# A change to a kernel

A Trainium2 kernel in raw Bass. Each change is traced through the code before it is run; then its result is given, and at the end why.

## The inputs

From the reference program:

~~~python
D_MODEL = 1024
BATCH = 1
SEQ = 256
DEPTH = 2
CHUNK = 128
N_SGU_GROUPS = 8
SGU_WIDTH = D_MODEL
SGU_GROUP = SGU_WIDTH // N_SGU_GROUPS
DIFF_HEAD_DIM = 64
N_DIFF_HEADS = D_MODEL // (2 * DIFF_HEAD_DIM)
DIFF_QK_WIDTH = N_DIFF_HEADS * 2 * DIFF_HEAD_DIM
DIFF_V_WIDTH = N_DIFF_HEADS * 2 * DIFF_HEAD_DIM
Q_BLOCK = 128
ROPE_THETA = 10000.0
N_BRANCH = 2
IN_WIDTH = 2 * SGU_WIDTH + 2 * DIFF_QK_WIDTH + DIFF_V_WIDTH + N_BRANCH * D_MODEL
SPLITS = [SGU_WIDTH, 2 * SGU_WIDTH, 2 * SGU_WIDTH + DIFF_QK_WIDTH,
          2 * SGU_WIDTH + 2 * DIFF_QK_WIDTH,
          2 * SGU_WIDTH + 2 * DIFF_QK_WIDTH + DIFF_V_WIDTH]
D_FF = 2816
ALPHA = (2.0 * DEPTH) ** 0.25
BETA = (8.0 * DEPTH) ** -0.25
LN_EPS = 1e-5
CHUNK_2 = 64
HEAD_DIM = 64
NORM_EPS = 1e-6
D_RWKV = D_MODEL // 2
N_RWKV_HEADS = D_RWKV // HEAD_DIM
D_CONV = D_MODEL // 2
CONV_WIDTH = 31
LORA_DECAY = 64
LORA_ICLR = 64
LORA_GATE = 128
GN_EPS = 1e-5 * HEAD_DIM
CONV_LN_EPS = 1e-5
N_C_LAYERS = DEPTH // 2
def setup_inputs(seed=0):
    out = dict(first_inputs(seed))
    for name, value in second_inputs(seed + 1).items():
        if name != "x":
            out[name + "_2"] = value
    return out
def setup_inputs(seed=0):
    import zlib
    import numpy as np
    out = dict(_drawn_inputs(seed))
    spreads = {}
    factors = {'gate_b': 8.0,
     'sgu_ln_g': 8.0,
     'sgu_ln_b': 8.0,
     'sgu_b': 8.0,
     'diff_ln_g': 8.0,
     'a_lnx_g_2': 4.812,
     'a_lnx_b_2': 3.525,
     'b_ln_g_2': 3.396,
     'b_ln_b_2': 3.613,
     'c_q_norm_g_2': 7.673,
     'c_k_norm_g_2': 8.0}
    for name, (base, spread) in spreads.items():
        noise = np.random.default_rng([zlib.crc32(name.encode()), seed]).standard_normal(out[name].shape)
        drawn = base * np.exp(spread * noise) if base else spread * noise
        out[name] = __import__('jax').numpy.asarray(drawn.astype(out[name].dtype))
    for name, factor in factors.items():
        out[name] = (out[name] * factor).astype(out[name].dtype)
    return out
~~~

## The kernel

This version passes the check below. Parts that the changes do not touch are left out, as marked.

~~~python
import math
from contextlib import ExitStack, contextmanager
import numpy as np
import concourse.bass as bass
import concourse.mybir as mybir
P = 128
T = 256
TB = T // P
D = 1024
KT = D // P
FF = 2816
STEP = 256
STEPS = FF // STEP
DEPTH = 2
HALF = 512
SLOTS = 6
UNIT = 2048
# ... lines 18 to 22 left out
HD = 64
# ... lines 24 to 27 left out
RH = 8
LORA = 256
RW = 512
CONV = 31
# ... lines 32 to 39 left out
        self.engine, self.held, self.loops = engine, held, []
        self.seen = {n: 1 for n in STARTED}
    def so_far(self, name):
        v = self.seen.get(name, 0)
        for i, per_pass in self.loops:
            if per_pass.get(name, 0):
                v = i * per_pass[name] + v
        return v
    def count(self, name, k=1):
        self.seen[name] = self.seen.get(name, 0) + k
    def next(self, name, k=1):
        self.count(name, k)
        return self.so_far(name)
# ... lines 53 to 57 left out
        before = dict(self.seen)
# ... lines 59 to 80 left out
def program(nc, a, out):
# ... lines 82 to 84 left out
    X = mybir.AxisListType.X
# ... lines 86 to 94 left out
    wh = [sb(f"wh{s}", [P, UNIT], f32r)[:, :] for s in range(4)]
    wl = [sb(f"wl{s}", [P, UNIT], f32r)[:, :] for s in range(4)]
    xT_at = -(-nc.sbuf_base // 32) * 32
    xTh = sb("xTh", [P, KT, T], f32r)
    xTl = sb("xTl", [P, KT, T], f32r)
# ... lines 100 to 109 left out
    ident = sb("ident", [P, P])
# ... lines 111 to 117 left out
    bank = [ctx.enter_context(nc.psum_tensor(f"bank{i}", [P, HALF], f32)) for i in range(8)]
# ... lines 119 to 169 left out
    def new(*ns):
        names.extend(ns)
# ... lines 172 to 181 left out
    new("sq", "x_new", "done", "head_var", "head_rstd", "c_ld", "sel_ready", "fsq", "fabs", "fln", "cumT_ready", "eT1_tr", "eT1_ready")
    new("mu_ld", "ab_ld", "late_ld", "q_ready", "prev0_ld", "prev1_ld", "lmix", "lora_ready", "lora_tr", "loraT_ready", "ups_mm", "za_ready")
    new("sag_ready", "g_ready", "cum_mm", "exp_ready", "tot_mm", "tot_ready", "kk_ready", "kk_sq", "k_new", "ab_ready", "rk_ready")
# ... lines 185 to 191 stand in the diff
        return bass.AP(tensor=ap.tensor, offset=ap.offset, ap=[[0, P], [1, n]])
    kq, kp = part(0, TB, RW), part(1024, TB, RW)
    k_new = part(2048, TB, RW)
    mu_lora, mu_k = part(3072, LORA), part(3328, RW)
    g_t = part(3072, TB, RW)
    kk = part(4096, TB, RW)
    sig = part(5120, TB, RW)
    beta = part(6144, TB, RW)
    conv_o = part(7168, 4, T)
    rho = part(8192, TB, RW)
    kappa = part(9216, TB, RW)
    alpha = part(10240, TB, RW)
    convw_rows = part(10240, RW)
    r_t = part(11264, TB, RW)
    glu = part(11264, TB, RW)
    rv_t = part(12288, TB, RW)
    cgate = part(12288, TB, RW)
    iclr_base, mu_r = part(13312, RW), part(13824, RW)
    decay_base = part(14336, RW)
    convw = part(14848, 4, 32)
    conv_b = part(14336, RW)
# ... lines 213 to 219 stand in the diff
    y_sq = part(9216, TB, RW)
    yflat = y[:, :, :].rearrange("p b n -> p (b n)")
    def two(t):
# ... lines 223 to 229 left out
    lnx_g, lnx_b = lora_up, gate_up
    k_k, k_a = (nc.alloc_sbuf_tensor_at(f"row{j}", [P, RW], f32, offset=hT_at + 4 * RW * j)[:, :] for j in range(2))
    mu_v, r_k = k_k, k_a
    gflat = gains[:, :, :].rearrange("p a n -> p (a n)")
    pair_t, pair_m = gflat[:, 0:P], gflat[:, P:2 * P]
    merge_m = [pair_m] + [gflat[:, (2 + m) * P:(3 + m) * P] for m in range(6)]
    gram_m = gflat[:, 8 * P:10 * P].rearrange("p (w t) -> p w t", w=2)
    cum_in, cum_ex = gflat[:, 10 * P:11 * P], gflat[:, 11 * P:12 * P]
    tot_m = gflat[:, 12 * P:12 * P + 2]
    h_sum, h_rstd, bonus = (gflat[:, 1544 + 16 * j:1560 + 16 * j] for j in range(3))
# ... lines 240 to 249 stand in the diff
        return t.rearrange("p (h a) -> p h a", a=1).broadcast_to([P, RH, HD])
    def both(t):
        return t.rearrange("p (a n) -> p a n", a=1).broadcast_to([P, TB, t.shape[1]])
    def four(t):
        return t.rearrange("p (a n) -> p a n", a=1).broadcast_to([P, 4, P])
# ... lines 255 to 273 left out
    def _(sp):
# ... lines 275 to 282 left out
        def up_unit(w1, w3, j, s, h):
            dst = wf[s].rearrange("p (k n) -> p k n", k=4)
# ... lines 285 to 291 left out
        def half_panel(w, col, s, h):
            load(s, (wf[s].rearrange("p (k n) -> p k n", k=4), rows(w)[:, 4 * h:4 * h + 4, ds(col, HALF)]))
# ... lines 294 to 333 left out
        half_panel(wa, 0, 1, 0)
        half_panel(wa, 0, 2, 1)
        half_panel(wa, 2 * HALF, 3, 0)
# ... lines 337 to 344 stand in the diff
        ffn(w1[1, 0], w3[1, 0], w2[1, 0])
        wc = a["c_w_in_2"][0]
# ... lines 347 to 350 left out
        for col, pair in ((HALF, 0), (D + HALF, 1), (2 * D + HALF, 0), (3 * D, 0), (3 * D + HALF, 1)):
# ... lines 352 to 361 left out
    def _(pool):
# ... lines 363 to 421 left out
        for dst, src in ((mu_lora, bcast_row(mu[0:1, 1536:1792], LORA)), (mu_k, bcast_row(mu[0:1, RW:2 * RW], RW)),
                         (decay_base, bcast_row(a["a_decay_base_2"], RW))):
# ... lines 424 to 430 left out
        for dst, src in ((lora_up[0:64, :], a["a_decay_up_2"][0]),
                         (lora_up[64:128, :], a["a_iclr_up_2"][0])):
            pool.dma_start(dst, src).then_inc(SEM["ab_ld"], 16)
        pool.wait_ge(SEM["pool"], c.next("pool"))
        def shift(dst, src, got):
            pool.wait_ge(SEM["q_ready"], c.next("q_ready"))
            pool.dma_start(dst[1:P, :, :], src[0:P - 1, :, :]).then_inc(SEM[got], 16)
            pool.dma_start(dst[0:1, 1, :], src[P - 1:P, 0, :]).then_inc(SEM[got], 16)
        shift(lora_p, lora_q, "prev0_ld")
        for dst, src in ((gate_up, a["a_gate_up_2"][0]), (k_a, bcast_row(a["a_k_a_2"], RW)),
                         (iclr_base, bcast_row(a["a_iclr_base_2"], RW))):
            pool.dma_start(dst, src).then_inc(SEM["ab_ld"], 16)
        shift(kp, kq, "prev1_ld")
        for dst, src in ((convw_rows[0:31, :], a["b_conv_w_2"][0]), (convw_rows[31:32, :], a["b_conv_b_2"]),
                         (mu_r, bcast_row(mu[0:1, 0:RW], RW))):
            pool.dma_start(dst, src).then_inc(SEM["ab_ld"], 16)
        pool.wait_ge(SEM["kk_ready"], c.next("kk_ready"))
        pool.dma_start(mu_v, bcast_row(mu[0:1, 2 * RW:3 * RW], RW)).then_inc(SEM["late_ld"], 16)
# ... lines 449 to 451 left out
        for dst, src in ((r_k, bcast_row(a["a_r_k_2"].rearrange("o h n -> o (h n)"), RW)),
                         (conv_g, bcast_row(a["b_ln_g_2"], RW)), (conv_b, bcast_row(a["b_ln_b_2"], RW)),
# ... lines 454 to 479 stand in the diff
            if n:
# ... lines 481 to 486 stand in the diff
            power(h_rstd[:, 8 * b:8 * b + 8], h_sum[:, 8 * b:8 * b + 8], 8, "head_var", "head_rstd")
        pool.wait_ge(SEM["ya_ready"], c.next("ya_ready", TB))
# ... lines 489 to 494 left out
        for dst, src in loads:
            pool.dma_start(dst, src).then_inc(SEM["c_ld"], 16)
# ... lines 497 to 513 left out
    def _(act):
        c = Counts(act, SEM["held"])
        def prep(s, dmas=1):
            act.wait_ge(SEM[f"ld{s}"], c.next(f"ld{s}", 16 * dmas))
            act.wait_ge(SEM[f"used{s}"], c.so_far(f"used{s}"))
            c.count(f"used{s}")
            act.activation(wh[s], wf[s], ACT.Copy).then_inc(SEM[f"hi{s}"], 1)
        def take_x(b, banks=(6, 7)):
            for r in range(2):
                act.wait_ge(SEM["tr"], c.next("tr"))
                act.activation(xTh[:, 4 * r:4 * r + 4, b * P:(b + 1) * P],
                               bank[banks[r]][:, :].rearrange("p (k t) -> p k t", k=4), ACT.Copy).then_inc(SEM["xt_hi"], 1)
# ... lines 526 to 626 left out
        for dst, src in ((mhalf[:, :], a["c_mhalf"]), (cs, a["c_rope"]), (tri, a["c_tri"]), (laminit, a["c_laminit"]),
                         (negm_f, a["c_negm"]), (identb_f, a["c_identb"])):
# ... lines 629 to 742 left out
        def lora_out(b):
# ... lines 744 to 747 left out
            act.activation(g_t[:, b, :], bank[4][:, :], ACT.Copy).then_inc(SEM["g_ready"], 1)
# ... lines 749 to 752 left out
        ins.then_inc(SEM["gen0"], 1)
        lora_out(1)
        prep(3)
        for b in range(TB):
            act.wait_ge(SEM["cum_mm"], c.next("cum_mm"))
            act.activation(rho[:, b, :], bank[6 + b][:, :], ACT.Exp, scale=DECAY).then_inc(SEM["exp_ready"], 1)
            act.activation(kappa[:, b, :], bank[6 + b][:, :], ACT.Exp, scale=-DECAY).then_inc(SEM["exp_ready"], 1)
        for b in range(TB):
            act.wait_ge(SEM["cum_mm"], c.next("cum_mm"))
            act.activation(alpha[:, b, :], bank[4 + b][:, :], ACT.Exp, scale=DECAY).then_inc(SEM["exp_ready"], 1)
        prep(0)
        prep(1)
        for b in range(TB):
            act.wait_ge(SEM["glu_tr"], c.next("glu_tr"))
            act.activation(gluT[:, :, CONV - 1 + b * P:CONV - 1 + (b + 1) * P],
                           bank[6 + b][:, :].rearrange("p (c t) -> p c t", c=4), ACT.Copy).then_inc(SEM["gluT_ready"], 1)
# ... lines 769 to 824 stand in the diff
        ffn(RMS, (2, RMS))
        ffn(RMS, (1, RMS))
        into_mixer(RMS)
        def norm_in(s, at, half, squares=fsq):
            act.wait_ge(SEM[f"used{s}"], c.so_far(f"used{s}"))
# ... lines 830 to 833 left out
            for b in range(TB):
                act.activation(squares[b], y[:, b, half * HALF:(half + 1) * HALF], ACT.Square).then_inc(SEM["fsq"], 1)
        def take_heads(w, half, banks=(6, 7)):
# ... lines 837 to 841 left out
        def half_x(b, r, bk):
            act.wait_ge(SEM["tr"], c.next("tr"))
            act.activation(xTh[:, 4 * r:4 * r + 4, b * P:(b + 1) * P], bank[bk][:, :].rearrange("p (k t) -> p k t", k=4), ACT.Copy)\
               .then_inc(SEM["xt_hi"], 1)
# ... lines 846 to 921 left out
    def _(dve):
# ... lines 923 to 931 left out
        def settle(ins):
            ins.then_inc(SEM["dve"], 1)
            dve.wait_ge(SEM["dve"], c.next("dve"))
        def take_x(b, banks=(6, 7)):
            for r in range(2):
                dve.wait_ge(SEM["xt_hi"], c.next("xt_hi"))
                at = slice(4 * r, 4 * r + 4), slice(b * P, (b + 1) * P)
                dve.tensor_tensor(xTl[:, at[0], at[1]], bank[banks[r]][:, :].rearrange("p (k t) -> p k t", k=4),
                                  xTh[:, at[0], at[1]].bitcast(f32), ALU.subtract).then_inc(SEM["xt_ready"], 1)
# ... lines 941 to 1247 left out
        small_scale = 2.0 ** -40
# ... lines 1249 to 1257 left out
        def unmixed(dst, mu, at, s):
            dve.wait_ge(SEM[f"used{s}"], c.so_far(f"used{s}"))
            for b in range(TB):
                ins = dve.tensor_tensor(kq[:, b, :], bank[2 * b + at][:, :], mu, ALU.mult)
            ins.then_inc(SEM["q_ready"], 1)
            dve.wait_ge(SEM["q_ready"], c.next("q_ready"))
            for b in range(TB):
                ins = dve.tensor_tensor(dst[:, b, :], bank[2 * b + at][:, :], kq[:, b, :], ALU.subtract)
            ins.then_inc(SEM[f"gen{at}"], 1)
            dve.wait_ge(SEM[f"gen{at}"], c.so_far(f"gen{at}"))
        def mixed_in(dst, src, got):
            dve.wait_ge(SEM[got], c.next(got, 32))
            return dve.tensor_tensor(dst, dst, src, ALU.add)
# ... lines 1271 to 1305 left out
        dve.scalar_tensor_tensor(k_new, kq, 1.0, k_new, ALU.add, ALU.mult).then_inc(SEM["k_new"], 1)
        dve.tensor_tensor(beta, kk, beta, ALU.mult).then_inc(SEM["dve"], 1)
# ... lines 1308 to 1311 left out
        dve.tensor_tensor(kappa, k_new, kappa, ALU.mult).then_inc(SEM["ab_ready"], 1)
# ... lines 1313 to 1317 left out
        settle(mixed_in(r_t, kp, "prev0_ld"))
        dve.scalar_tensor_tensor(rho, r_t, small_scale, rho, ALU.mult, ALU.mult).then_inc(SEM["rk_ready"], 1)
# ... lines 1320 to 1336 stand in the diff
                   .then_inc(SEM["tap0"], 1)
            for ct in range(3):
                dve.wait_ge(SEM["dve"], c.so_far("dve") - 2)
                if j == 0:
                    ins = dve.tensor_scalar(conv_o[:, ct, :], gluT[:, ct, 0:T], convw[:, ct, 0:1], convw[:, ct, CONV:CONV + 1],
                                            ALU.mult, ALU.add)
                else:
                    ins = dve.scalar_tensor_tensor(conv_o[:, ct, :], gluT[:, ct, j:j + T], convw[:, ct, j:j + 1],
# ... lines 1345 to 1381 stand in the diff
            dve.memset(state[o * HD:(o + 1) * HD, :, (1 - o) * HD:(2 - o) * HD], 0.0)
        dve.wait_ge(SEM["s_mm"], c.next("s_mm"))
# ... lines 1384 to 1398 stand in the diff
            settle(dve.tensor_reduce(s, heads(y_sq[:, b, :]), X, ALU.add))
            dve.tensor_scalar(s, s, 1.0 / HD, GN_EPS, ALU.mult, ALU.add).then_inc(SEM["head_var"], 1)
        def gated_y(b):
# ... lines 1402 to 1405 left out
            dve.tensor_tensor(t, t, r_t[:, b, :], ALU.add).then_inc(SEM["ya_ready"], 1)
        def conv_stats(b):
            settle(dve.bn_stats(stats[:, 0, :], bank[6 + b][:, :]))
            c.hold()
# ... lines 1410 to 1417 stand in the diff
        for b in range(TB):
# ... lines 1419 to 1431 stand in the diff
        out_of_mixer(full)
        ffn(full, rms, 1.0)
        ffn(rms, rms, 1.0)
        into_mixer(rms)
        def head_squares(squares=fsq):
            for b in range(TB):
                dve.wait_ge(SEM["fsq"], c.next("fsq"))
                settle(dve.tensor_reduce(fss[:, b, :], squares[b].rearrange("p (h d) -> p h d", d=HD), X, ALU.add))
                dve.tensor_scalar(fss[:, b, :], fss[:, b, :], 1.0 / HD, RMS_EPS, ALU.mult, ALU.add).then_inc(SEM["head_var"], 1)
# ... lines 1441 to 1449 left out
        def half_x(b, r, bk):
            dve.wait_ge(SEM["xt_hi"], c.next("xt_hi"))
# ... lines 1452 to 1484 left out
        at = slice(0, KT * FOX)
# ... lines 1486 to 1566 left out
    def _(pe):
        c = Counts(pe, SEM["held"])
        def three(o, lh, ll, rh, rl, start, stop):
            pe.matmul(o, lh, rh, start=start, stop=False)
            pe.matmul(o, lh, rl, start=False, stop=False)
            return pe.matmul(o, ll, rh, start=False, stop=stop)
# ... lines 1573 to 1576 left out
        def unit(s, h, b, o, tiles=(0, 1, 2, 3)):
            if b == 0 and 0 in tiles:
                pe.wait_ge(SEM[f"lo{s}"], c.next(f"lo{s}"))
            for q in tiles:
                ins = tile(s, 4 * h + q, q, b, o)
            if b == TB - 1 and 3 in tiles:
                ins.then_inc(SEM[f"used{s}"], 1)
            return ins
        def whole_unit(s, h, outs):
            pe.wait_ge(SEM[f"lo{s}"], c.next(f"lo{s}"))
            for q in range(4):
                for b in range(TB):
                    ins = tile(s, 4 * h + q, q, b, outs[b])
            ins.then_inc(SEM[f"used{s}"], 1)
        def free(at, taken=True):
            pe.wait_ge(SEM[f"gen{at}"], c.so_far(f"gen{at}"))
            if taken:
                c.count(f"gen{at}")
        def outs(at):
            return [bank[2 * b + at][:, :] for b in range(TB)]
# ... lines 1597 to 1600 left out
        def x_in():
            pe.wait_ge(SEM["xt_ready"], c.next("xt_ready"))
        def turn(b, src, ready, banks=(6, 7)):
            if ready:
                pe.wait_ge(SEM[ready], c.next(ready))
            for r in range(2):
                for q in range(4):
                    k = 4 * r + q
                    ins = pe.transpose(bank[banks[r]][:, q * P:(q + 1) * P],
                                       src(b, k) if callable(src) else src[:, b, k * P:(k + 1) * P], ident[:, :])
                ins.then_inc(SEM["tr"], 1)
# ... lines 1612 to 1695 left out
        def last_blocks(src):
            for h in range(2):
                unit(h, h, 1, bank[2][:, :])
            unit(2, 0, 1, bank[3][:, :])
            turn(0, src, "x_ready")
            unit(3, 1, 1, bank[3][:, :])
# ... lines 1702 to 1712 left out
        for l in range(DEPTH):
# ... lines 1714 to 1767 left out
            def half_panel(p, b):
                for h in range(2):
                    ins = unit(2 * p + h, h, b, bank[2 * b + p][:, :])
                if b == 0:
                    ins.then_inc(SEM["pb"], 1)
# ... lines 1773 to 1871 left out
        for at, m in ((6, cum_in), (4, cum_ex)):
# ... lines 1873 to 1882 left out
            for b in range(TB):
                ins = pe.matmul(bank[4][:, q:q + 1], sig[:, b, q * P:(q + 1) * P], tot_m[:, b:b + 1], start=b == 0, stop=b == TB - 1)
# ... lines 1885 to 2028 stand in the diff
        def turn_heads(half, banks=(6, 7)):
            for b in range(TB):
# ... lines 2031 to 2037 left out
        def scores(h):
            q = h % 2
            for at, t, n in ((0, slice(0, P), P), (P, slice(P, T), T)):
                o = [bank[score_banks[q][m]][:, at:at + n] for m in range(2)]
                for m in range(2):
                    pair = selr[:, 2 * h + m, :]
# ... lines 2044 to 2141 left out
        for _ in range(2):
# ... lines 2143 to 2164 left out
    before, up_to = r[:, None] < r[None, :], r[:, None] <= r[None, :]
# ... lines 2166 to 2185 left out
def kernel(**inputs):
# ... lines 2187 to 2195 left out
    got = run_bass_kernel_spmd(nc, [{f"in_{n}": v for n, v in arrays.items()}], core_ids=[0])
    return got.results[0]["out"]
~~~

## The check

Each version is built for the chip and then run in the instruction-level simulator with its race detector on. The run must end, and the outputs must be finite and agree with the reference within bounds. A version can fail by a data race, a semaphore race, a deadlock, NaN or inf, wrong values, a read of memory that it has not written, or a refusal by the build. The simulator fills memory that was never written with NaN and refuses most reads of bytes that still belong to an earlier tile.

## Change 1, to the kernel above

~~~diff
--- before.py
+++ after.py
@@ -185,7 +185,7 @@
     new("cw_tr", "cw_ready", "glu_ready", "glu_tr", "gluT_ready", "conv_done", "convT", "conv_n", "yb_ready", "v_in")
     new("rows_tr", "rows_ready", "gram_mm", "gram_ready", "n_ready", "turned", "z_mm", "zp_ready", "d_mm", "d_ready", "dt_mm", "dt_ready")
     new("w_mm", "w_ready", "u_mm", "u_ready", "s_mm", "state_in", "y_mm", "yc_ready", "yc_sq", "ya_ready")
-    new("made", "tap", "tap0", "tap_in", "rk_made", "bonus_done", "post_made")
+    new("made", "v_out", "gram_cp", "gram_made", "d0_ready", "dt0_ready", "tap", "tap0", "tap_in", "rk_made", "bonus_done", "post_made")
     SEM = {n: ctx.enter_context(nc.semaphore(n)) for n in names}
     block = ctx.enter_context(nc.Block())
     def bcast_row(ap, n):
@@ -213,7 +213,7 @@
     k_grams = [part(at, 4, 2, P) for at in (0, 1024, 4096, 5120)]
     b_grams = [part(at, 4, P) for at in (10240, 10752, 8192, 8704)]
     w_s = part(13312, TB, RW)
-    tap_s = part(13312, 4, T)
+    tap_s = part(2048, 4, T)
     u_s = part(2048, TB, RW)
     y_rwkv = part(6144, TB, RW)
     y_conv = part(7168, TB, RW)
@@ -240,10 +240,12 @@
     tot_s = gflat[:, 1592:1596]
     state = yflat[:, 0:4 * P].rearrange("p (q n) -> p q n", q=4)
     N_t, D_t, DT_t, Z_t = ([wf[s][:, g * HALF:(g + 1) * HALF].rearrange("p (a t) -> p a t", a=4) for g in range(4)]
-                           for s in range(4))
+                           for s in (0, 3, 2, 1))
     rows_T = [nc.alloc_sbuf_tensor_at(f"rows_T{b}", [P, 4, 4, P], f32, offset=xT_at + 4 * KT * T * b) for b in range(TB)]
     ROW_A, ROW_R, ROW_B, ROW_K = range(4)
-    gram_bank = (1, 3, 0, 2)
+    start_bank, z_bank, fill_bank = (1, 3, 4, 5), (1, 3), (0, 2)
+    FILLS = [("key", u) for u in range(4)] + [("beta", g) for g in range(2)] + [("key", u) for u in range(4, 8)] + [("beta", g) for g in (2, 3)]
+    FIRST_FILL, FIRST_TAP = 3, 9
     def heads(t):
         return t.rearrange("p (h n) -> p h n", n=HD)
     def per_head(t):
@@ -337,8 +339,8 @@
         half_panel(wa, 2 * HALF, 1, 1)
         w_ab = a["ab_w_out_2"][0]
         half_panel(w_ab, 0, 0, 0)
-        for h in range(2):
-            half_panel(w_ab, HALF, 2 + h, h)
+        half_panel(w_ab, HALF, 2, 1)
+        half_panel(w_ab, HALF, 3, 0)
         half_panel(w_ab, 0, 1, 1)
         sp.wait_ge(SEM["y_mm"], c.next("y_mm", TB))
         ffn(w1[0, 1], w3[0, 1], w2[0, 1])
@@ -454,26 +456,29 @@
                          (lnx_g, bcast_row(a["a_lnx_g_2"], RW)), (lnx_b, bcast_row(a["a_lnx_b_2"], RW))):
             pool.dma_start(dst, src).then_inc(SEM["late_ld"], 16)
         shift(kp, kq, "prev0_ld")
-        shift(kp, kq, "prev1_ld")
         def product(dst, s0, s1, op=ALU.mult):
             pool.tensor_tensor(dst, s0, s1, op).then_inc(SEM["made"], 1)
             pool.wait_ge(SEM["made"], c.next("made"))
         pool.wait_ge(SEM["ab_ld"], c.next("ab_ld", 16 * 9))
         for g in range(4):
-            pool.wait_ge(SEM["gram_ready"], c.next("gram_ready"))
-            pool.tensor_tensor(N_t[g], N_t[g], four(ident[:, :]), ALU.add).then_inc(SEM["n_ready"], 1)
             pool.wait_ge(SEM["n_ready"], c.next("n_ready"))
-            pool.tensor_tensor(DT_t[g], N_t[g], four(pair_t), ALU.mult).then_inc(SEM["dt_ready"], 1)
+            pool.tensor_tensor(DT_t[g], N_t[g], four(pair_t), ALU.mult).then_inc(SEM["dt0_ready"], 1)
+        shift(kp, kq, "prev1_ld")
+        pool.wait_ge(SEM["v_out"], c.next("v_out"))
+        pool.wait_ge(SEM["prev1_ld"], c.next("prev1_ld", 64))
+        pool.tensor_tensor(rv_t, rv_t, kp, ALU.add).then_inc(SEM["v_in"], 1)
         pool.wait_ge(SEM["late_ld"], c.next("late_ld", 16 * 6))
         pool.wait_ge(SEM["rk_ready"], c.next("rk_ready"))
         product(r_t, r_t, k_new)
         pool.tensor_tensor(r_t, r_t, both(r_k), ALU.mult).then_inc(SEM["rk_made"], 1)
-        pool.wait_ge(SEM["bonus_done"], c.next("bonus_done"))
-        for b in range(TB):
-            product(heads(r_t[:, b, :]), heads(rv_t[:, b, :]), per_head(bonus[:, 8 * b:8 * b + 8]))
-        product(r_t, r_t, both(lnx_b), ALU.add)
-        product(r_t, r_t, g_t)
-        pool.tensor_tensor(g_t, g_t, both(lnx_g), ALU.mult).then_inc(SEM["post_made"], 1)
+        for kind, n in FILLS:
+            pool.wait_ge(SEM["gram_cp"], c.next("gram_cp"))
+            if kind == "key":
+                t = k_grams[n // 2][:, 2 * (n % 2):2 * (n % 2) + 2, :, :]
+                m = gram_m.rearrange("p (a w) t -> p a w t", a=1).broadcast_to([P, 2, 2, P])
+            else:
+                t, m = b_grams[n], four(gram_m[:, 1, :])
+            pool.tensor_tensor(t, t, m, ALU.mult).then_inc(SEM["gram_made"], 1)
         pool.wait_ge(SEM["tap0"], c.next("tap0"))
         for n in range(CONV - 1):
             pool.wait_ge(SEM["tap_in"], c.next("tap_in"))
@@ -481,6 +486,12 @@
                 pool.wait_ge(SEM["tap"], c.next("tap"))
             pool.tensor_tensor(conv_o[:, 3, :], conv_o[:, 3, :], tap_s[:, n % 4, :], ALU.add).then_inc(SEM["tap"], 1)
         c.count("tap")
+        pool.wait_ge(SEM["bonus_done"], c.next("bonus_done"))
+        for b in range(TB):
+            product(heads(r_t[:, b, :]), heads(rv_t[:, b, :]), per_head(bonus[:, 8 * b:8 * b + 8]))
+        product(r_t, r_t, both(lnx_b), ALU.add)
+        product(r_t, r_t, g_t)
+        pool.tensor_tensor(g_t, g_t, both(lnx_g), ALU.mult).then_inc(SEM["post_made"], 1)
         for b in range(TB):
             norm(b)
         for b in range(TB):
@@ -769,56 +780,82 @@
         act.wait_ge(SEM["tot_mm"], c.next("tot_mm"))
         act.activation(tot_s, bank[4][:, 0:4], ACT.Exp, scale=DECAY).then_inc(SEM["tot_ready"], 1)
         prep(2)
-        prep(3)
-        def take_rows(g, w):
+        def take_rows(g, w, bk):
             act.wait_ge(SEM["rows_tr"], c.next("rows_tr"))
             q = 2 * (g % 2)
             act.activation(rows_T[g // 2][:, q:q + 2, w:4:2, :],
-                           bank[4 + g][:, :].rearrange("p (q w t) -> p q w t", q=2, w=2), ACT.Copy).then_inc(SEM["rows_ready"], 1)
-        def copied(dst, g, at, got, to):
+                           bank[bk][:, :].rearrange("p (q w t) -> p q w t", q=2, w=2), ACT.Copy).then_inc(SEM["rows_ready"], 1)
+        def copied(dst, i, at, got, to):
             act.wait_ge(SEM[got], c.next(got))
-            act.activation(dst[g], bank[at + g % 2][:, :].rearrange("p (a t) -> p a t", a=4), ACT.Copy).then_inc(SEM[to], 1)
-        def taken(dst, b, bk, got, to):
-            act.wait_ge(SEM[got], c.next(got))
-            act.activation(dst[:, b, :], bank[bk][:, :], ACT.Copy).then_inc(SEM[to], 1)
-        for g in range(4):
-            take_rows(g, ROW_A)
-        prep(1)
-        for g in range(4):
-            take_rows(g, ROW_R)
+            act.activation(dst[i % 4], bank[at + i % 2][:, :].rearrange("p (a t) -> p a t", a=4), ACT.Copy).then_inc(SEM[to], 1)
+        def take_gram(f):
+            kind, n = FILLS[f]
+            act.wait_ge(SEM["gram_mm"], c.next("gram_mm"))
+            if kind == "key":
+                act.activation(k_grams[n // 2][:, 2 * (n % 2):2 * (n % 2) + 2, :, :],
+                               bank[fill_bank[f % 2]][:, :].rearrange("p (a w t) -> p a w t", a=2, w=2), ACT.Copy)\
+                   .then_inc(SEM["gram_cp"], 1)
+            else:
+                act.activation(b_grams[n], bank[fill_bank[f % 2]][:, :].rearrange("p (a t) -> p a t", a=4), ACT.Copy)\
+                   .then_inc(SEM["gram_cp"], 1)
         def tap(n):
             if n >= 4:
                 act.wait_ge(SEM["tap"], c.so_far("tap") + n - 3)
             act.activation(tap_s[:, n % 4, :], gluT[:, 3, n + 1:n + 1 + T], ACT.Copy, scale=convw[:, 3, n + 1:n + 2])\
                .then_inc(SEM["tap_in"], 1)
+        def taken(dst, b, bk, got, to):
+            act.wait_ge(SEM[got], c.next(got))
+            act.activation(dst[:, b, :], bank[bk][:, :], ACT.Copy).then_inc(SEM[to], 1)
+        for g in (0, 2):
+            take_rows(g, ROW_A, 4 + g)
+        prep(3)
+        for g in (1, 3):
+            take_rows(g, ROW_A, 4 + g)
+        for g in range(2):
+            take_rows(g, ROW_R, 6 + g)
+        prep(1)
+        for g in range(2, 4):
+            take_rows(g, ROW_R, 4 + g)
+        c.count("gram_mm", 4)
+        act.wait_ge(SEM["v_in"], c.next("v_in"))
+        act.wait_ge(SEM["rk_made"], c.next("rk_made"))
         n = 0
-        for m in range(1, 7):
-            for g in range(4):
-                if m < 6:
-                    copied(D_t, g, 4, "d_mm", "d_ready")
-                copied(DT_t, g, 6, "dt_mm", "dt_ready")
-                for _ in range(2 if g == 3 else 1):
+        for i in range(24):
+            if i < 20:
+                copied(D_t, i, 4, "d_mm", "d_ready")
+            copied(DT_t, i, 6, "dt_mm", "dt_ready")
+            if 0 <= i - FIRST_FILL < len(FILLS):
+                take_gram(i - FIRST_FILL)
+            if i == 17:
+                taken(w_s, 0, 0, "w_mm", "w_ready")
+            if i >= FIRST_TAP:
+                for _ in range(2):
                     tap(n)
                     n += 1
         act.wait_ge(SEM["tap"], c.next("tap", CONV - 1))
-        taken(w_s, 0, 4, "w_mm", "w_ready")
-        taken(u_s, 0, 5, "u_mm", "u_ready")
-        taken(w_s, 1, 1, "w_mm", "w_ready")
-        taken(u_s, 1, 3, "u_mm", "u_ready")
+        taken(u_s, 0, 4, "u_mm", "u_ready")
+        taken(w_s, 1, 2, "w_mm", "w_ready")
         def silu_conv(b):
             act.wait_ge(SEM["conv_n"], c.next("conv_n"))
             act.activation(y_conv[:, b, :], y_conv[:, b, :], ACT.Silu).then_inc(SEM["yb_ready"], 1)
         def y_squares(b):
             act.wait_ge(SEM["yc_ready"], c.next("yc_ready"))
             act.activation(y_sq[:, b, :], y_rwkv[:, b, :], ACT.Square).then_inc(SEM["yc_sq"], 1)
-        y_squares(0)
+        def out_x(b, r, bk):
+            act.wait_ge(SEM["tr"], c.next("tr"))
+            act.activation(xTh[:, 4 * r:4 * r + 4, b * P:(b + 1) * P], bank[bk][:, :].rearrange("p (k t) -> p k t", k=4), ACT.Copy)\
+               .then_inc(SEM["xt_hi"], 1)
         for b in range(TB):
             silu_conv(b)
+        taken(u_s, 1, 4, "u_mm", "u_ready")
+        y_squares(0)
+        out_x(0, 1, 6)
+        out_x(1, 1, 7)
         y_squares(1)
+        out_x(0, 0, 4)
+        out_x(1, 0, 5)
         c.count("gen1", 3)
         c.count("gen0", 3)
-        for b in range(TB):
-            take_x(b)
         prep(4, 2)
         prep(5, 2)
         out_of_mixer(RMS)
@@ -1320,17 +1357,12 @@
         low(2)
         low(3)
         dve.wait_ge(SEM["late_ld"], c.next("late_ld", 16 * 6))
-        c.count("gen0")
-        unmixed(rv_t, mu_v, 0, 1)
         def masked(dst, bk, mask, got, to):
             dve.wait_ge(SEM[got], c.next(got))
             dve.tensor_tensor(dst, bank[bk][:, :].rearrange("p (a t) -> p a t", a=4), four(mask), ALU.mult).then_inc(SEM[to], 1)
-        def key_grams(u):
-            dve.wait_ge(SEM["gram_mm"], c.next("gram_mm"))
-            dve.tensor_tensor(k_grams[u // 2][:, 2 * (u % 2):2 * (u % 2) + 2, :, :],
-                              bank[4 + u % 4][:, :].rearrange("p (a w t) -> p a w t", a=2, w=2),
-                              gram_m.rearrange("p (a w) t -> p a w t", a=1).broadcast_to([P, 2, 2, P]), ALU.mult)\
-               .then_inc(SEM["gram_ready"], 1)
+        def with_identity(g, behind):
+            dve.wait_ge(SEM["gram_ready"], c.so_far("gram_ready") + behind)
+            dve.tensor_tensor(N_t[g], N_t[g], four(ident[:, :]), ALU.add).then_inc(SEM["n_ready"], 1)
         def tap(j):
             if j == 0:
                 dve.tensor_scalar(conv_o[:, 3, :], gluT[:, 3, 0:T], convw[:, 3, 0:1], convw[:, 3, CONV:CONV + 1], ALU.mult, ALU.add)\
@@ -1345,37 +1377,31 @@
                                                    conv_o[:, ct, :], ALU.mult, ALU.add)
                 ins.then_inc(SEM["dve"], 1)
                 c.count("dve")
-        for g in range(2):
-            masked(N_t[g], gram_bank[g], gram_m[:, 0, :], "gram_mm", "gram_ready")
-        mixed_in(rv_t, kp, "prev1_ld").then_inc(SEM["v_in"], 1)
-        for g in range(2, 4):
-            masked(N_t[g], gram_bank[g], gram_m[:, 0, :], "gram_mm", "gram_ready")
+        for g in (0, 2):
+            for q in range(2):
+                masked(N_t[g + q], start_bank[g + q], gram_m[:, 0, :], "gram_mm", "gram_ready")
+            for q in range(2):
+                with_identity(g + q, q + 1)
+            c.count("gram_ready", 2)
+        c.count("gen0")
+        unmixed(rv_t, mu_v, 0, 1)
+        dve.sem_inc(SEM["v_out"], 1)
+        for g in range(4):
+            masked(D_t[g], start_bank[g], pair_m, "turned", "d0_ready")
         low(1)
-        dve.wait_ge(SEM["v_in"], c.next("v_in"))
         dve.wait_ge(SEM["cw_ready"], c.next("cw_ready"))
-        for u in range(4):
-            key_grams(u)
         dve.wait_ge(SEM["lo1"], c.so_far("lo1"))
-        for g in range(4):
-            masked(D_t[g], gram_bank[g], pair_m, "turned", "d_ready")
-        for u in range(4, 8):
-            key_grams(u)
-        tap(0)
-        for g in range(4):
-            masked(b_grams[g], 4 + g, gram_m[:, 1, :], "gram_mm", "gram_ready")
-        dve.wait_ge(SEM["rk_made"], c.next("rk_made"))
-        dve.tensor_reduce(bonus, r_t.rearrange("p b (h n) -> p (b h) n", n=HD), X, ALU.add).then_inc(SEM["bonus_done"], 1)
-        j = 1
-        for m in range(1, 7):
-            for g in range(4):
-                masked(Z_t[g], gram_bank[g], merge_m[m], "z_mm", "zp_ready")
-                for _ in range(2 if g % 2 and m < 5 else 1):
-                    if j < CONV:
-                        tap(j)
-                        j += 1
-        while j < CONV:
-            tap(j)
-            j += 1
+        j = 0
+        for i in range(24):
+            masked(Z_t[i % 4], z_bank[i % 2], merge_m[i // 4 + 1], "z_mm", "zp_ready")
+            if i == 6:
+                dve.wait_ge(SEM["rk_made"], c.next("rk_made"))
+                dve.tensor_reduce(bonus, r_t.rearrange("p b (h n) -> p (b h) n", n=HD), X, ALU.add).then_inc(SEM["bonus_done"], 1)
+            for _ in range(2 if i % 2 and i > 3 else 1):
+                if j < CONV:
+                    tap(j)
+                    j += 1
+        assert j == CONV
         dve.wait_ge(SEM["dve"], c.so_far("dve"))
         dve.sem_inc(SEM["conv_done"], 1)
         for o in range(2):
@@ -1384,15 +1410,15 @@
         dve.wait_ge(SEM["tot_ready"], c.next("tot_ready"))
         for o in range(2):
             f = slice(o * HD, (o + 1) * HD)
-            ins = dve.scalar_tensor_tensor(state[f, :, f], bank[4][f, 0:256].rearrange("p (q n) -> p q n", q=4), 1.0 / small_scale,
+            ins = dve.scalar_tensor_tensor(state[f, :, f], bank[5][f, 0:256].rearrange("p (q n) -> p q n", q=4), 1.0 / small_scale,
                                            tot_s[f, :].rearrange("p (q a) -> p q a", a=1).broadcast_to([HD, 4, HD]), ALU.mult, ALU.mult)
         ins.then_inc(SEM["state_in"], 1)
         def centred(b):
             dve.wait_ge(SEM["y_mm"], c.next("y_mm"))
-            s = h_sum[:, 8 * b:8 * b + 8]
-            settle(dve.tensor_reduce(s, heads(bank[2 * b][:, :]), X, ALU.add))
+            s, o = h_sum[:, 8 * b:8 * b + 8], bank[3 * b][:, :]
+            settle(dve.tensor_reduce(s, heads(o), X, ALU.add))
             settle(dve.tensor_scalar(s, s, -1.0 / HD, None, ALU.mult))
-            dve.tensor_tensor(heads(y_rwkv[:, b, :]), heads(bank[2 * b][:, :]), per_head(s), ALU.add).then_inc(SEM["yc_ready"], 1)
+            dve.tensor_tensor(heads(y_rwkv[:, b, :]), heads(o), per_head(s), ALU.add).then_inc(SEM["yc_ready"], 1)
         def spread(b):
             dve.wait_ge(SEM["yc_sq"], c.next("yc_sq"))
             s = h_sum[:, 8 * b:8 * b + 8]
@@ -1410,8 +1436,12 @@
             settle(dve.bn_aggr(mv[:, b, :], stats[:, 0, :]))
             dve.tensor_scalar(ve[:, b:b + 1], mv[:, b, 1:2], LN_EPS, None, ALU.add).then_inc(SEM["var"], 1)
             settle(dve.scalar_tensor_tensor(y_conv[:, b, :], bank[6 + b][:, :], mv[:, b, 0:1], conv_g, ALU.subtract, ALU.mult))
+        def out_x(b, r, bk):
+            dve.wait_ge(SEM["xt_hi"], c.next("xt_hi"))
+            at = slice(4 * r, 4 * r + 4), slice(b * P, (b + 1) * P)
+            dve.tensor_tensor(xTl[:, at[0], at[1]], bank[bk][:, :].rearrange("p (k t) -> p k t", k=4),
+                              xTh[:, at[0], at[1]].bitcast(f32), ALU.subtract).then_inc(SEM["xt_ready"], 1)
         dve.wait_ge(SEM["post_made"], c.next("post_made"))
-        centred(0)
         dve.wait_ge(SEM["convT"], c.next("convT", TB))
         for b in range(TB):
             conv_stats(b)
@@ -1419,13 +1449,16 @@
             dve.wait_ge(SEM["rstd"], c.next("rstd"))
             dve.scalar_tensor_tensor(y_conv[:, b, :], y_conv[:, b, :], rstd[:, b:b + 1], conv_b, ALU.mult, ALU.add)\
                .then_inc(SEM["conv_n"], 1)
+        centred(0)
+        out_x(0, 1, 6)
+        out_x(1, 1, 7)
         spread(0)
+        centred(1)
         gated_y(0)
-        centred(1)
         spread(1)
+        out_x(0, 0, 4)
         gated_y(1)
-        for b in range(TB):
-            take_x(b)
+        out_x(1, 0, 5)
         low(4)
         low(5)
         full = RmsNorm(1.0)
@@ -1885,144 +1918,186 @@
         ins.then_inc(SEM["tot_mm"], 1)
         free(0)
         whole_unit(3, 0, outs(0))
-        whole_unit(1, 1, outs(0))
         pe.wait_ge(SEM["gluT_ready"], c.next("gluT_ready", TB))
         pe.wait_ge(SEM["tot_ready"], c.next("tot_ready"))
-        def turn_rows(g, pair):
+        def turn_rows(g, pair, bk):
             for i in range(2):
                 q = 2 * (g % 2) + i
                 for w, t in enumerate(pair):
-                    ins = pe.transpose(bank[4 + g][:, (2 * i + w) * P:(2 * i + w + 1) * P], t[:, g // 2, q * P:(q + 1) * P],
-                                       ident[:, :])
+                    ins = pe.transpose(bank[bk][:, (2 * i + w) * P:(2 * i + w + 1) * P], t[:, g // 2, q * P:(q + 1) * P], ident[:, :])
             ins.then_inc(SEM["rows_tr"], 1)
         def row(b, h, w):
             return rows_T[b][(h % 2) * HD:(h % 2 + 1) * HD, h // 2, w, :]
         def tokens(t, b, h):
             return t[:, b, h * HD:(h + 1) * HD]
         pe.wait_ge(SEM["ab_ready"], c.next("ab_ready"))
-        for g in range(4):
-            turn_rows(g, (alpha, beta))
+        for g in (0, 2):
+            turn_rows(g, (alpha, beta), 4 + g)
+        whole_unit(1, 1, outs(0))
+        for g in (1, 3):
+            turn_rows(g, (alpha, beta), 4 + g)
         pe.wait_ge(SEM["gen1"], c.so_far("gen1"))
-        def gram_pairs(b, banks, w):
+        for b in range(TB):
+            pe.wait_ge(SEM["rows_ready"], c.next("rows_ready", 3 - 2 * b))
             for q in range(4):
                 for o in range(2):
-                    ins = pe.matmul(bank[banks[2 * b + o]][:, q * P:(q + 1) * P], row(b, 2 * q + o, ROW_B), row(b, 2 * q + o, w),
-                                    start=True, stop=True)
+                    ins = pe.matmul(bank[start_bank[2 * b + o]][:, q * P:(q + 1) * P], row(b, 2 * q + o, ROW_B),
+                                    row(b, 2 * q + o, ROW_A), start=True, stop=True)
                     if q == 3:
                         ins.then_inc(SEM["gram_mm"], 1)
-        for b in range(TB):
-            pe.wait_ge(SEM["rows_ready"], c.next("rows_ready", 2))
-            if b:
-                pe.wait_ge(SEM["gen0"], c.so_far("gen0"))
-            gram_pairs(b, gram_bank, ROW_A)
         pe.wait_ge(SEM["rk_ready"], c.next("rk_ready"))
-        for g in range(4):
-            turn_rows(g, (rho, kappa))
-        pe.wait_ge(SEM["rows_ready"], c.next("rows_ready", 4))
-        def key_grams(u):
-            b = u // 4
-            for i in range(2):
-                h = u // 2 % 2 + 4 * (u % 2) + 2 * i
-                f = slice(u // 2 % 2 * HD, (u // 2 % 2 + 1) * HD)
-                ins = pe.matmul(bank[4 + u % 4][:, i * 2 * P:(i + 1) * 2 * P], row(b, h, ROW_K),
-                                rows_T[b][f, h // 2, ROW_A:ROW_R + 1, :], start=True, stop=True)
-            ins.then_inc(SEM["gram_mm"], 1)
-        for u in range(4):
-            key_grams(u)
+        for g in range(2):
+            turn_rows(g, (rho, kappa), 6 + g)
         for g in range(4):
             pe.wait_ge(SEM["n_ready"], c.next("n_ready"))
             for i in range(4):
-                ins = pe.transpose(bank[gram_bank[g]][:, i * P:(i + 1) * P], N_t[g][:, i, :], ident[:, :])
+                ins = pe.transpose(bank[start_bank[g]][:, i * P:(i + 1) * P], N_t[g][:, i, :], ident[:, :])
             ins.then_inc(SEM["turned"], 1)
-        c.count("gram_ready", 4)
-        for u in range(4, 8):
-            pe.wait_ge(SEM["gram_ready"], c.next("gram_ready"))
-            key_grams(u)
-        for b in range(TB):
-            pe.wait_ge(SEM["gram_ready"], c.next("gram_ready", 2))
-            gram_pairs(b, range(4, 8), ROW_R)
+        for g in range(2, 4):
+            pe.wait_ge(SEM["rows_ready"], c.next("rows_ready"))
+            turn_rows(g, (rho, kappa), 4 + g)
+        pe.wait_ge(SEM["gen0"], c.so_far("gen0"))
+        def fill(f):
+            kind, n = FILLS[f]
+            if f > 1:
+                pe.wait_ge(SEM["gram_cp"], c.next("gram_cp"))
+            o = bank[fill_bank[f % 2]]
+            if kind == "key":
+                b, par = n // 4, n // 2 % 2
+                for i in range(2):
+                    ins = pe.matmul(o[:, i * 2 * P:(i + 1) * 2 * P], row(b, par + 4 * (n % 2) + 2 * i, ROW_K),
+                                    rows_T[b][par * HD:(par + 1) * HD, 2 * (n % 2) + i, ROW_A:ROW_R + 1, :], start=True, stop=True)
+            else:
+                for q in range(4):
+                    h = 2 * q + n % 2
+                    ins = pe.matmul(o[:, q * P:(q + 1) * P], row(n // 2, h, ROW_B), row(n // 2, h, ROW_R), start=True, stop=True)
+            ins.then_inc(SEM["gram_mm"], 1)
         def four_products(bk, left, right, to):
             for i in range(4):
                 ins = pe.matmul(bank[bk][:, i * P:(i + 1) * P], left[:, i, :], right[:, i, :], start=True, stop=True)
             ins.then_inc(SEM[to], 1)
-        pe.wait_ge(SEM["dt_ready"], c.next("dt_ready", 4))
-        for m in range(1, 7):
-            for g in range(4):
-                pe.wait_ge(SEM["d_ready"], c.next("d_ready"))
-                four_products(gram_bank[g], N_t[g], D_t[g], "z_mm")
-            if m == 1:
-                pe.wait_ge(SEM["gram_ready"], c.next("gram_ready", 4))
-            for g in range(4):
-                pe.wait_ge(SEM["zp_ready"], c.next("zp_ready"))
-                pe.wait_ge(SEM["dt_ready"], c.so_far("dt_ready") + max(0, g - 1))
-                if m < 6:
-                    pe.wait_ge(SEM["d_ready"], c.so_far("d_ready") + max(0, g - 1))
-                    four_products(4 + g % 2, DT_t[g], Z_t[g], "d_mm")
-                four_products(6 + g % 2, Z_t[g], DT_t[g], "dt_mm")
-            c.count("dt_ready", 4)
-        def state_in(b, bk, q, w):
-            pe.matmul(bank[bk][:, q * P:(q + 1) * P], rows_T[b][:, q, w, :], state[:, q, :], start=True, stop=False)
-        def first_w(b, bk):
-            for h in range(RH):
-                if b and h % 2 == 0:
-                    state_in(b, bk, h // 2, ROW_A)
-                ins = pe.matmul(bank[bk][:, h * HD:(h + 1) * HD], k_grams[2 * b + h % 2][:, h // 2, 0, :], tokens(rv_t, b, h),
-                                start=not b, stop=not b or h % 2 == 1)
-            ins.then_inc(SEM["w_mm"], 1)
+        def z_products(i):
+            if i < 4:
+                pe.wait_ge(SEM["d0_ready"], c.next("d0_ready"))
+            else:
+                pe.wait_ge(SEM["d_ready"], c.so_far("d_ready") + i - 3)
+            if i > 1:
+                pe.wait_ge(SEM["zp_ready"], c.so_far("zp_ready") + i - 1)
+            four_products(z_bank[i % 2], N_t[i % 4], D_t[i % 4], "z_mm")
+        def merge_products(i):
+            g = i % 4
+            pe.wait_ge(SEM["zp_ready"], c.so_far("zp_ready") + i + 1)
+            if i < 4:
+                pe.wait_ge(SEM["dt0_ready"], c.next("dt0_ready"))
+            if i > 1:
+                pe.wait_ge(SEM["dt_ready"], c.so_far("dt_ready") + i - 1)
+            if i < 20:
+                if i > 1:
+                    pe.wait_ge(SEM["d_ready"], c.so_far("d_ready") + i - 1)
+                four_products(4 + g % 2, DT_t[g], Z_t[g], "d_mm")
+            four_products(6 + g % 2, Z_t[g], DT_t[g], "dt_mm")
+        def key_values(b, bk, w, start, stop, heads_=range(RH)):
+            for h in heads_:
+                ins = pe.matmul(bank[bk][:, h * HD:(h + 1) * HD], k_grams[2 * b + h % 2][:, h // 2, w, :], tokens(rv_t, b, h),
+                                start=start and h == 0, stop=stop and h == RH - 1)
+            return ins
+        def state_in(bk, w, stop):
+            for q in range(4):
+                ins = pe.matmul(bank[bk][:, q * P:(q + 1) * P], rows_T[1][:, q, w, :], state[:, q, :], start=False,
+                                stop=stop and q == 3)
+            return ins
         def solved(b, bk):
             pe.wait_ge(SEM["w_ready"], c.next("w_ready"))
             for h in range(RH):
                 ins = pe.matmul(bank[bk][:, h * HD:(h + 1) * HD], DT_t[2 * b + h % 2][:, h // 2, :], tokens(w_s, b, h),
                                 start=True, stop=True)
             ins.then_inc(SEM["u_mm"], 1)
-        def outputs_of(b, bk):
+        def updates_out(b, bk):
             for h in range(RH):
-                o = bank[bk][:, h * HD:(h + 1) * HD]
-                if b and h % 2 == 0:
-                    state_in(b, bk, h // 2, ROW_R)
-                pe.matmul(o, k_grams[2 * b + h % 2][:, h // 2, 1, :], tokens(rv_t, b, h), start=not b, stop=False)
-                ins = pe.matmul(o, b_grams[2 * b + h % 2][:, h // 2, :], tokens(u_s, b, h), start=False,
-                                stop=not b or h % 2 == 1)
+                ins = pe.matmul(bank[bk][:, h * HD:(h + 1) * HD], b_grams[2 * b + h % 2][:, h // 2, :], tokens(u_s, b, h),
+                                start=False, stop=h == RH - 1)
             ins.then_inc(SEM["y_mm"], 1)
-        pe.wait_ge(SEM["v_in"], c.next("v_in"))
-        first_w(0, 4)
-        pe.wait_ge(SEM["dt_ready"], c.so_far("dt_ready"))
-        solved(0, 5)
+        def state_of(left, right, start, stop):
+            for h in range(RH):
+                o = bank[5][(h % 2) * HD:(h % 2 + 1) * HD, (h // 2) * HD:(h // 2 + 1) * HD]
+                ins = pe.matmul(o, tokens(left, 0, h), tokens(right, 0, h), start=start and h < 2, stop=stop and h > RH - 3)
+            return ins
+        for i in range(24):
+            z_products(i)
+            if i > 1:
+                merge_products(i - 2)
+            if 0 <= i - 2 - FIRST_FILL < len(FILLS):
+                fill(i - 2 - FIRST_FILL)
+            if i == 18:
+                pe.wait_ge(SEM["gram_cp"], c.next("gram_cp", 2))
+                pe.wait_ge(SEM["gram_made"], c.next("gram_made", len(FILLS)))
+                pe.wait_ge(SEM["v_in"], c.next("v_in"))
+                key_values(0, 0, 0, True, True).then_inc(SEM["w_mm"], 1)
+            if i == 20:
+                key_values(1, 2, 0, True, False)
+            if i == 22:
+                pe.wait_ge(SEM["w_ready"], c.so_far("w_ready") + 1)
+                key_values(0, 0, 1, True, False)
+        pe.wait_ge(SEM["d_ready"], c.next("d_ready", 20))
+        state_of(kappa, rv_t, True, False)
+        merge_products(22)
+        pe.wait_ge(SEM["dt_ready"], c.so_far("dt_ready") + 22)
+        solved(0, 4)
+        merge_products(23)
         pe.wait_ge(SEM["u_ready"], c.next("u_ready"))
-        for h in range(RH):
-            o = bank[4][(h % 2) * HD:(h % 2 + 1) * HD, (h // 2) * HD:(h // 2 + 1) * HD]
-            pe.matmul(o, tokens(kappa, 0, h), tokens(rv_t, 0, h), start=True, stop=False)
-            ins = pe.matmul(o, tokens(beta, 0, h), tokens(u_s, 0, h), start=False, stop=True)
-        ins.then_inc(SEM["s_mm"], 1)
-        outputs_of(0, 0)
+        state_of(beta, u_s, False, True).then_inc(SEM["s_mm"], 1)
+        updates_out(0, 0)
+        pe.wait_ge(SEM["zp_ready"], c.next("zp_ready", 24))
+        key_values(1, 3, 1, True, False)
+        pe.wait_ge(SEM["state_in"], c.next("state_in"))
+        state_in(2, ROW_A, True).then_inc(SEM["w_mm"], 1)
+        state_in(3, ROW_R, False)
+        pe.wait_ge(SEM["dt_ready"], c.next("dt_ready", 24))
         pe.wait_ge(SEM["conv_done"], c.next("conv_done"))
         pe.wait_ge(SEM["tap"], c.next("tap", CONV - 1))
         for b in range(TB):
             for ct in range(4):
                 ins = pe.transpose(bank[6 + b][:, ct * P:(ct + 1) * P], conv_o[:, ct, b * P:(b + 1) * P], ident[:, :])
             ins.then_inc(SEM["convT"], 1)
-        pe.wait_ge(SEM["state_in"], c.next("state_in"))
-        first_w(1, 1)
-        solved(1, 3)
+        solved(1, 4)
         pe.wait_ge(SEM["u_ready"], c.next("u_ready"))
-        outputs_of(1, 2)
-        pe.wait_ge(SEM["yb_ready"], c.next("yb_ready", TB))
-        def second_exit(src, ready):
-            turn(0, src, ready)
-            for _ in range(2):
-                x_in()
-            free(0, False)
-            for h in range(2):
-                unit(h, h, 0, bank[0][:, :])
-            turn(1, src, ready)
-            free(1, False)
-            for h in range(2):
-                ins = unit(2 + h, h, 0, bank[1][:, :])
-            ins.then_inc(SEM["half"], 1)
-            for _ in range(2):
-                x_in()
-            last_blocks(y)
-        second_exit(lambda b, k: (y_rwkv if k < 4 else y_conv)[:, b, (k % 4) * P:(k % 4 + 1) * P], "ya_ready")
+        updates_out(1, 3)
+        def turn_half(src, bk):
+            for q in range(4):
+                ins = pe.transpose(bank[bk][:, q * P:(q + 1) * P], src[:, q * P:(q + 1) * P], ident[:, :])
+            ins.then_inc(SEM["tr"], 1)
+        def part_unit(s, h, b, bk, start, stop):
+            if b == 0:
+                pe.wait_ge(SEM[f"lo{s}"], c.next(f"lo{s}"))
+            t = slice(b * P, (b + 1) * P)
+            for q in range(4):
+                k = 4 * h + q
+                r = slice(q * HALF, (q + 1) * HALF)
+                ins = three(bank[bk][:, :], xTh[:, k, t], xTl[:, k, t], wh[s][:, r], wl[s][:, r], start and q == 0, stop and q == 3)
+            if b:
+                ins.then_inc(SEM[f"used{s}"], 1)
+            return ins
+        for b in range(TB):
+            pe.wait_ge(SEM["yb_ready"], c.next("yb_ready"))
+            turn_half(y_conv[:, b, :], 6 + b)
+        pe.wait_ge(SEM["ya_ready"], c.next("ya_ready"))
+        turn_half(y_rwkv[:, 0, :], 4)
+        x_in()
+        part_unit(1, 1, 0, 0, True, False)
+        part_unit(2, 1, 0, 1, True, False)
+        x_in()
+        x_in()
+        part_unit(0, 0, 0, 0, False, True)
+        part_unit(3, 0, 0, 1, False, True).then_inc(SEM["half"], 1)
+        part_unit(1, 1, 1, 2, True, False)
+        pe.wait_ge(SEM["yc_ready"], c.next("yc_ready", TB))
+        pe.wait_ge(SEM["ya_ready"], c.next("ya_ready"))
+        turn_half(y_rwkv[:, 1, :], 5)
+        part_unit(2, 1, 1, 3, True, False)
+        x_in()
+        part_unit(0, 0, 1, 2, False, True)
+        turn(0, y, "x_ready")
+        part_unit(3, 0, 1, 3, False, True)
         ffn(y, "x_ready", y)
         ffn(y, "x_ready", y)
         into_mixer(y)
~~~

### Trace

1. The hunks, in diff order.
 - Names: adds `v_out`, `gram_cp`, `gram_made`, `d0_ready`, `dt0_ready`.
 - `tap_s` moves from 13312 to 2048, over `k_new` and `u_s`.
 - N, D, DT, Z now lie in `wf` 0, 3, 2, 1. New `start_bank`, `z_bank`, `fill_bank`, `FILLS`, `FIRST_FILL` 3, `FIRST_TAP` 9.
 - SP: `w_ab` HALF units go h1 to slot 2 and h0 to slot 3.
 - Pool: no identity add; `dt0_ready`, the `rv_t` add, a masking loop over `FILLS`, then the taps, then the bonus products.
 - ACT: row copies reordered; gram copies, taps and `w_s` inside a 24-trip loop; `out_x` replaces `take_x`.
 - DVE: N masking before `unmixed(rv_t)`; 24 Z masks with taps; state from bank 5; `y` from banks 0 and 3; `out_x`.
 - PE: row turns, start grams, pipelined merges, fills, split accumulations, split exit units.

2. `tap_s` over `k_new`. The last readers of `k_new` are the DVE product into `kappa` (before `ab_ready`) and Pool's `product(r_t, r_t, k_new)`. ACT runs `act.wait_ge(SEM["rk_made"], ...)` before any tap, and `rk_made` follows the wait on `made`. `u_s` is written after `act.wait_ge(SEM["tap"], c.next("tap", CONV - 1))`, so all 30 Pool reads are over. The overlay closes.

3. Slot order. Is `wf[3]` free when `masked(D_t[g], ...)` writes it? DVE's `low(3)`, behind ACT's `prep(3)`, precedes it in DVE's queue. After that the D masks wait on `turned`. Z lies in `wf[1]`, and `dve.wait_ge(SEM["lo1"], c.so_far("lo1"))` stands before the first Z mask. No wrong ordering shows here, though `low` itself is left out.

4. Row turns. The A rows go g0 to bank 4, g2 to bank 6, g1 to bank 5, g3 to bank 7, and ACT takes them in the same order. PE's `3 - 2 * b` waits for 3 copies at b=0 (g0, g2, g1, so `rows_T[0]` is complete and banks 4 and 5 are read out) and for the fourth at b=1. The R rows g0, g1 reuse banks 6, 7 with all four copies done. R g2 and g3 wait for copies 5 and 6.

5. Copies 7 and 8 are the reads of banks 6 and 7 for R g2, g3. Does PE wait for them before `four_products(6 + g % 2, Z_t[g], DT_t[g], "dt_mm")` in `merge_products(0)`? That call waits on `zp_ready` 1 and `dt0_ready` 1. DVE's part of the chain goes back through `low(1)` to ACT's `prep(1)`, which stands before those two copies; Pool's goes back to `n_ready`. Neither reaches copy 7. The printed lines give no semaphore order there. By time the copies follow `prep(1)` directly, while DVE still has a 2048-element `low(1)` and a Z mask to do, so an actual overlap is unlikely, but a detector working on order alone could name bank 6. This stays open as a possible race.

6. Pool's early waits. For `dt0_ready` it needs four `n_ready`, from DVE after the start grams. `shift(kp, kq, "prev1_ld")` needs the next `q_ready`, given by `unmixed(rv_t, ...)`, and `prev1_ld` reaches 64 after two shifts of two 16-count transfers each. `v_out` follows the final `gen0` wait. `v_in` and `rk_made` then release ACT, and Pool enters its `FILLS` loop. No cycle so far.

7. The fills by number. `FILLS` has 4 + 2 + 4 + 2 = 12 entries. PE issues fill 0 after `merge_products(3)` at i=5 and fill f at i=f+5; ACT takes fill f at its own trip i=f+3. So `take_gram` runs in trips 3 to 14 and `gram_cp` reaches 12 only at trip 14. Fill banks alternate 0 and 2, with fill f waiting for copy f-2 through `if f > 1`. Banks and counts agree.

8. The taps by number. ACT starts them at trip 9, two a trip, 15 trips, 30 = `CONV - 1`. Trip 9 gives n=0 and 1, trip 10 gives n=2 and 3, with no wait. Trip 11 first takes fill 8, making `gram_cp` 9, then calls `tap(4)`: `act.wait_ge(SEM["tap"], c.so_far("tap") + n - 3)`, which asks for one tap done by Pool.

9. Can Pool have done that tap? Its code reads `for kind, n in FILLS: pool.wait_ge(SEM["gram_cp"], c.next("gram_cp"))`, and only after the whole loop `pool.wait_ge(SEM["tap0"], ...)` and the tap loop with `.then_inc(SEM["tap"], 1)`. Nine copies let Pool finish fills 0 to 8. Its next wait wants `gram_cp` 10, which `take_gram(9)` gives at ACT trip 12. ACT stands at trip 11 waiting for `tap`, and Pool stands in the fill loop waiting for ACT.

10. Is another source of `tap` possible? In the printed lines only Pool's tap-loop instruction increments it; DVE's first tap signals `tap0`. An initial count, if there were one, would also be in ACT's `so_far`, so one more increment would still be required. The Trainium skill's overview gives each engine its own instruction stream, so Pool cannot run its taps ahead of a wait in that stream. The cycle is closed on every timing.

11. Does anything stop the run earlier? PE up to i=13 needs `d_ready` only from trips ACT has passed, so ACT does get to trip 11: `merge_products(9)`, (10) and (11) need `d_ready` and `dt_ready` only up to 10, and DVE's Z masks wait on PE alone apart from `rk_made`. DVE's `tap(0)` comes at its trip 0. All engines then drain behind ACT and Pool.

12. The tail, briefly. `state_of` uses bank 5 after `d_ready` 20. `updates_out(1, 3)` is read by `bank[3 * b]` at b=1, and b=0 reads bank 0. `part_unit` pairs slots 1 and 0 for the first output half and 2 and 3 for the second, matching the SP order. The tail is not reached.

13. Weighing. The mutual wait between ACT's `tap(4)` at trip 11 and Pool's tenth `gram_cp` wait holds on every schedule. The missing wait for row copies 7 and 8 lies earlier in the program but may be hidden by timing; it is the main rival, as a race. The forecast is that the run stops with ACT and Pool waiting on each other.

Verdict before the run: it deadlocks (chance of passing: 3 in 100).

### Result

The version failed with a data race.

~~~text
PsumBankConflict: PSUM bank conflict (core 0): PE WRITE(bank6) and the earlier Activation READ(bank6) both use PSUM bank 6, partitions 0-31, and nothing orders them: the earlier instruction is Activation instruction #720 and engine PE is only synchronized with Activation instructions through #719.
Prior Instruction I-2341 : ACT Activation wait:S[rows_tr]>=7 out=[dt.float32@rows_T1_59_set+128:[[2048, 128], [256, 4], [1, 128]]] in=[dt.float32@bank6_set:[[512, 128], [1, 512]], 0, 1, 0] func=ActivationFunctionType.Copy  update:S[rows_ready]++1
Current Instruction I-10467 :  PE Matmult out=[dt.float32@bank6_set:[[512, 128], [1, 128]]] in=[dt.float32@wf2_set:[[2048, 128], [1, 128]], dt.float32@wf1_set:[[2048, 128], [1, 128]]] start_tensor_calc=True stop_tensor_calc=True tile_size=(128, 128) tile_position=(0, 0) 
~~~

## Trying a fix

Step 5 found this: the bank6 READ, Activation #720 with rows_tr>=7, is row copy 7; the PE WRITE is `merge_products(0)`, while PE has counted six `rows_ready`. PE needs the last two counts. The cycle of steps 8 and 9 stands behind it: Pool needs ACT's order of fills and taps.

~~~diff
--- before.py
+++ after.py
@@ -472,5 +472,5 @@
         product(r_t, r_t, k_new)
         pool.tensor_tensor(r_t, r_t, both(r_k), ALU.mult).then_inc(SEM["rk_made"], 1)
-        for kind, n in FILLS:
+        def mask_gram(kind, n):
             pool.wait_ge(SEM["gram_cp"], c.next("gram_cp"))
             if kind == "key":
@@ -480,6 +480,11 @@
                 t, m = b_grams[n], four(gram_m[:, 1, :])
             pool.tensor_tensor(t, t, m, ALU.mult).then_inc(SEM["gram_made"], 1)
+        for f in range(FIRST_TAP - FIRST_FILL):
+            mask_gram(*FILLS[f])
         pool.wait_ge(SEM["tap0"], c.next("tap0"))
         for n in range(CONV - 1):
+            f = FIRST_TAP - FIRST_FILL + n // 2
+            if n % 2 == 0 and f < len(FILLS):
+                mask_gram(*FILLS[f])
             pool.wait_ge(SEM["tap_in"], c.next("tap_in"))
             if n:
@@ -1957,4 +1962,5 @@
             pe.wait_ge(SEM["rows_ready"], c.next("rows_ready"))
             turn_rows(g, (rho, kappa), 4 + g)
+        pe.wait_ge(SEM["rows_ready"], c.next("rows_ready", 2))
         pe.wait_ge(SEM["gen0"], c.so_far("gen0"))
         def fill(f):
~~~

PE's wait for `rows_ready` 8 covers the reads of banks 6 and 7, and ACT reaches both copies without a merge. Pool masks fills 0 to 5, then fills 6 to 11 each before a pair of taps, as ACT issues them, so `tap` 1 needs only `gram_cp` 7. PE's wait at i=18 cannot block ACT's trip 14, so `gram_made` still reaches 12. The main risk is the tail, which has not run yet: its bank reuse and its partial sums. Chance of passing: 76 in 100.

The patched version passed the check.

The check passed, which bears out that both the unordered PSUM access and the cycle behind it are gone, and that the tail runs; the patched version was not run on a chip. The patch is a cure and keeps `FIRST_TAP` at 9. It also holds `z_products(0)` and `z_products(1)`, which write banks 1 and 3, until row copies 7 and 8 are done; only the merge products need that wait. No run tested the new wait or the Pool order alone.

## Why change 1 failed

Two engines on one PSUM bank and quadrant must be kept apart, and the hardware does not arbitrate: this is the rule of the Trainium skill's PSUM page. `merge_products(1)` had the same gap at bank 7 with copy 8. In the earlier kernel, `pe.wait_ge(SEM["rows_ready"], c.next("rows_ready", 4))` before `key_grams` covered these copies.

The second fault has its own rule: when two in-order streams feed each other, neither may put work that waits for a later item of the other in front of an item that the other needs before it can give that later item. Before the change DVE masked the grams, and the four `gram_ready` waits in front of Pool's tap loop were for DVE's masks of `N_t`, which need no tap.

On a chip, an overlap at bank 6 would raise `PSUM_COLLISION`. But copy 7 directly follows `prep(1)` while DVE still runs `low(1)` and a Z mask, so whether a chip would overlap them is unclear (not run).

The trace in hindsight. Step 5 found the missing wait and the right instructions, and said that a detector working on order alone could name bank 6, but called an actual overlap "unlikely" and left the race open. Step 13 then discounted it as one that "may be hidden by timing" and ranked the deadlock above it. The check runs with a race detector, and the message objects because "nothing orders them", whatever the margin. Step 5's own chain, ending at `prep(1)`, already showed that no order exists.

Step 11 asked what stops the run earlier but looked only for stalled waits. `merge_products(0)` runs at i=2. ACT cannot reach trip 11 without `dt_mm` from earlier merges, so the conflict is met before the deadlock.

The deadlock in steps 8 to 10 still follows from the printed lines, but the failing run ended before it, so no run showed it. The patched version does not have it: Pool masks fill 6 before its first tap and one more fill before each later pair up to fill 11, so `tap(4)` waits for no copy that ACT takes after it.

To carry over. When a pipelined rewrite drops a wait that covered several PSUM copies, count the consumer's waits against all the copies and trace any indirect chain to the exact instruction in the other engine's queue; a chain ending one instruction short is a race to an order-based detector, however wide the timing margin. Place such a race in program order before ranking it below a later deadlock, and mend both.
